# A change to a kernel

A Trainium2 kernel in Tile for eight cores. Each change is traced through the code before it is run; then its result is given, and at the end why.

## The inputs

From the reference program:

~~~python
D_MODEL = 1024
BATCH = 1
SEQ = 2048
DEPTH = 1
CONV_CH = 512
CONV_WIDTH = 31
N_HEADS = 8
N_KV_HEADS = 2
HEAD_DIM = 64
WINDOW = 128
ATTN_BLOCK = 128
N_GROUPS = 4
EXPERTS_PER_GROUP = 8
N_EXPERTS = N_GROUPS * EXPERTS_PER_GROUP
EXPERT_TOP_K = 2
D_FF_EXPERT = 512
MOE_BLOCK = 128
NORM_EPS = 1e-6
Q_DIM = N_HEADS * HEAD_DIM
KV_DIM = N_KV_HEADS * HEAD_DIM
IN_COLS = 2 * CONV_CH + Q_DIM + 2 * KV_DIM + 2 * D_MODEL
kernel_name = "hybrid_conv_swa_sink_alibi_hiermoe"
_drawn_inputs = setup_float32
def setup_float32(seed: int = 0) -> dict:
    key = jax.random.key(0)
    ks = jax.random.split(key, 24)
    f32 = jnp.float32
    def nrm(k, shape, scale):
        return jax.random.normal(k, shape, f32) * scale
    L = DEPTH
    return {
        "x": jax.random.normal(ks[0], (BATCH, SEQ, D_MODEL), f32),
        "g_mix": 1.0 + nrm(ks[1], (L, D_MODEL), 0.02),
        "w_in": nrm(ks[2], (L, D_MODEL, IN_COLS), D_MODEL ** -0.5),
        "w_dw": nrm(ks[3], (L, CONV_WIDTH, 1, CONV_CH), CONV_WIDTH ** -0.5),
        "b_dw": nrm(ks[4], (L, CONV_CH), 0.02),
        "ln_conv_g": 1.0 + nrm(ks[5], (L, CONV_CH), 0.02),
        "ln_conv_b": nrm(ks[6], (L, CONV_CH), 0.02),
        "sinks": nrm(ks[7], (L, N_HEADS), 0.5),
        "w_conv_out": nrm(ks[8], (L, CONV_CH, D_MODEL), CONV_CH ** -0.5),
        "w_attn_out": nrm(ks[9], (L, Q_DIM, D_MODEL), Q_DIM ** -0.5),
        "w_out": nrm(ks[10], (L, D_MODEL, D_MODEL), D_MODEL ** -0.5),
        "g_ffn": 1.0 + nrm(ks[11], (L, D_MODEL), 0.02),
        "w_group": nrm(ks[12], (L, D_MODEL, N_GROUPS), D_MODEL ** -0.5),
        "b_group": nrm(ks[13], (L, N_GROUPS), 0.01),
        "w_expert": nrm(ks[14], (L, D_MODEL, N_EXPERTS), D_MODEL ** -0.5),
        "b_expert": nrm(ks[15], (L, N_EXPERTS), 0.01),
        "w_gate": nrm(ks[16], (L, N_EXPERTS, D_MODEL, D_FF_EXPERT), D_MODEL ** -0.5),
        "w_up": nrm(ks[17], (L, N_EXPERTS, D_MODEL, D_FF_EXPERT), D_MODEL ** -0.5),
        "w_down": nrm(ks[18], (L, N_EXPERTS, D_FF_EXPERT, D_MODEL), D_FF_EXPERT ** -0.5),
        "g_final": 1.0 + nrm(ks[19], (D_MODEL,), 0.02),
    }
def setup_float32(seed=0):
    import zlib
    import numpy as np
    out = dict(_drawn_inputs(seed))
    spreads = {}
    factors = {'g_mix': 3.146,
     'ln_conv_g': 10.199,
     'ln_conv_b': 11.262,
     'sinks': 37.742,
     'b_group': 24.378,
     'b_expert': 18.337,
     'g_final': 8.059,
     'b_dw': 6.489,
     'g_ffn': 4.526}
    for name, (base, spread) in spreads.items():
        noise = np.random.default_rng([zlib.crc32(name.encode()), seed]).standard_normal(out[name].shape)
        drawn = base * np.exp(spread * noise) if base else spread * noise
        out[name] = __import__('jax').numpy.asarray(drawn.astype(out[name].dtype))
    for name, factor in factors.items():
        out[name] = (out[name] * factor).astype(out[name].dtype)
    return out
def setup_inputs():
    return {k: jnp.asarray(v).astype(jnp.bfloat16) for k, v in setup_float32(0).items()}
~~~

## The kernel

This version passes the check below.

~~~python
import ml_dtypes
import numpy as np
import concourse.bass as bass
from concourse import mybir
F32 = mybir.dt.float32
F32R = mybir.dt.float32r
BF = mybir.dt.bfloat16
I32 = mybir.dt.int32
U32 = mybir.dt.uint32
AF = mybir.ActivationFunctionType
ALU = mybir.AluOpType
AX = mybir.AxisListType
ET = mybir.EngineType
GROUPS = [list(range(8))]
EPS = 1e-6
MAXB = 20
def input_shard_spec():
    return {}
def _consts():
    c = {}
    c["ident"] = np.eye(128, dtype=np.float32)
    q = np.arange(128)[:, None]
    k = np.arange(256)[None, :]
    rel = 128 + q - k
    ok = (rel >= 0) & (rel < 128)
    slopes = np.array([2.0 ** (-(h + 1)) for h in range(8)], np.float32)
    bias = np.where(ok[:, None, :], -slopes[None, :, None] * rel[:, None, :].astype(np.float32), np.float32(-1e30))
    c["bias"] = np.ascontiguousarray(bias.astype(ml_dtypes.bfloat16))
    fl = np.zeros((8, 128, 2), np.float32)
    fl[1:, :, 0] = 1.0
    fl[0, :, 1] = -1e30
    c["flags"] = fl
    c["triu"] = np.triu(np.ones((128, 128), np.float32), 1)
    io = np.zeros((128, 160), np.float32)
    io[:, :128] = np.arange(128)[None]
    io[:, 128] = np.arange(128)
    io[:, 132:148] = np.arange(16)[None]
    c["iota"] = io
    return c
def kernel(tc, ins, outs):
    nc = tc.nc
    out = outs[0]
    V, S, G, T = nc.vector, nc.scalar, nc.gpsimd, nc.tensor
    consts = {k: nc.inline_tensor(v, name="cst_" + k) for k, v in _consts().items()}
    x = ins["x"][0]
    pid = nc.sync.partition_id()
    pidg = nc.gpsimd.partition_id()
    XE = nc.dram_tensor("xe_all", [2048, 1024], BF)
    Y = nc.dram_tensor("y_part", [2048, 1024], BF)
    from contextlib import ExitStack
    with ExitStack() as st:
        per = st.enter_context(tc.tile_pool(name="per", bufs=1))
        ps = st.enter_context(tc.tile_pool(name="ps", bufs=2, space=bass.MemoryType.PSUM))
        def psum(shape, dt=F32, tag="mm", bufs=None):
            return ps.tile(shape, dt, tag=tag, name=tag, bufs={"mm": 5, "tr": 2, "sm": 1}[tag])
        identf = per.tile([128, 128], F32, name="identf")
        nc.sync.dma_start(out=identf[:], in_=consts["ident"][:, :])
        identb = per.tile([128, 128], BF, name="identb")
        V.tensor_copy(identb[:], identf[:])
        onesf = per.tile([128, 128], F32, name="onesf")
        V.memset(onesf[:], 1.0)
        onesr = per.tile([128, 128], F32R, name="onesr")
        V.tensor_scalar(onesr[:], onesf[:], 1.0 / 512, 0.0, op0=ALU.mult, op1=ALU.add)
        neghalf = per.tile([128, 4], F32, name="neghalf")
        V.memset(neghalf[:], -0.5)
        xo = per.tile([128, 2, 1024], BF, name="xo")
        h = per.tile([128, 2, 1024], F32, name="h")
        iot = per.tile([128, 160], F32, name="iot")
        nc.scalar.dma_start(out=iot[:], in_=consts["iota"][:, :])
        def rsqrt_mean(ssum, n, name, pool):
            ms = pool.tile([128, 1], F32, name=name + "_ms", tag="rsq_ms", bufs=3)
            V.tensor_scalar(ms[:], ssum, 1.0 / n, EPS, op0=ALU.mult, op1=ALU.add)
            rs = pool.tile([128, 1], F32, name=name + "_rs", tag="rsq_rs", bufs=3)
            G.tensor_tensor(rs[:], ms[:], neghalf[:, 0:1], op=ALU.pow)
            return rs
        def row_bcast(dst, rs, pool):
            dg = pool.tile([128, 128], F32, name="dg", tag="dg", bufs=2)
            V.tensor_scalar_mul(dg[:], identf[:], rs)
            T.matmul(dst, onesf[:], dg[:], start=True, stop=True)
        ew = st.enter_context(tc.tile_pool(name="ew", bufs=1))
        wgt = ew.tile([128, 4, 8, 512], BF, name="wgt")
        wut = ew.tile([128, 4, 8, 512], BF, name="wut")
        wdt = ew.tile([128, 4, 4, 1024], BF, name="wdt")
        def load_expert(e):
            nc.sync.dma_start(out=wgt[:, e], in_=ins["w_gate"][0, bass.ds(pid + 8 * e, 1)].rearrange("o (k p) n -> p (o k) n", p=128))
            nc.sync.dma_start(out=wut[:, e], in_=ins["w_up"][0, bass.ds(pid + 8 * e, 1)].rearrange("o (k p) n -> p (o k) n", p=128))
            nc.sync.dma_start(out=wdt[:, e], in_=ins["w_down"][0, bass.ds(pid + 8 * e, 1)].rearrange("o (k p) n -> p (o k) n", p=128))
        with ExitStack() as mx:
            mp = mx.enter_context(tc.tile_pool(name="mp", bufs=1))
            wp = mx.enter_context(tc.tile_pool(name="wp", bufs=3))
            X0 = ExitStack()
            xp = X0.enter_context(tc.tile_pool(name="xp", bufs=1))
            xh = xp.tile([128, 1024], BF, name="xh")
            nc.sync.dma_start(out=xh[:], in_=x[bass.ds((pid * 256 + 1920) % 2048, 128), :])
            for j in range(2):
                nc.sync.dma_start(out=xo[:, j, :], in_=x[bass.ds(pid * 256 + j * 128, 128), :])
            w_in = ins["w_in"][0].rearrange("(k p) n -> p k n", p=128)
            def load_w(c0, src=None):
                w = wp.tile([128, 8, 256], BF, tag="win", name="win")
                nc.sync.dma_start(out=w[:], in_=(w_in if src is None else src)[:, :, c0:c0 + 256])
                return w
            vecs = {}
            def load_cols(name, n):
                tb = mp.tile([128, n], BF, name=name + "_b")
                nc.scalar.dma_start(out=tb[:], in_=ins[name][0].rearrange("(k p) -> p k", p=128))
                t = mp.tile([128, n], F32, name=name + "_f")
                V.tensor_copy(t[:], tb[:])
                vecs[name] = t
            load_cols("g_mix", 8)
            flg = mp.tile([128, 2], F32, name="flg")
            nc.sync.dma_start(out=flg[:], in_=consts["flags"][bass.ds(pid, 1), :, :].rearrange("o p f -> p (o f)"))
            rsb = xp.tile([128, 384], F32, name="rsb")
            prs = psum([128, 384])
            for i, src in enumerate([xh[:], xo[:, 0, :], xo[:, 1, :]]):
                jnk = xp.tile([128, 1024], BF, tag="jnk", name="jnk", bufs=1)
                ss = mp.tile([128, 1], F32, tag="ss", name="ss", bufs=3)
                S.activation(jnk[:], src, AF.Square, accum_out=ss[:])
                rs = rsqrt_mean(ss[:], 1024, "x", mp)
                row_bcast(prs[:, i * 128:(i + 1) * 128], rs[:], mp)
            V.tensor_copy(rsb[:], prs[:])
            xT = [mp.tile([128, 8, 384], BF, name="xT%d" % i) for i in range(2)]
            def split(dst, f32src, idx):
                S.copy(dst[0][idx], f32src)
                V.tensor_tensor(dst[1][idx], f32src, dst[0][idx], op=ALU.subtract)
            for k in range(8):
                pt = psum([128, 384], BF, tag="tr")
                for i, src in enumerate([xh[:, k * 128:(k + 1) * 128], xo[:, 0, k * 128:(k + 1) * 128], xo[:, 1, k * 128:(k + 1) * 128]]):
                    T.transpose(pt[:, i * 128:(i + 1) * 128], src, identb[:])
                t = xp.tile([128, 384], F32, tag="xt", name="xt", bufs=2)
                V.scalar_tensor_tensor(t[:], pt[:], vecs["g_mix"][:, k:k + 1], rsb[:], op0=ALU.mult, op1=ALU.mult)
                split(xT, t[:], (slice(None), k, slice(None)))
            X0.close()
            def proj_fm(dst, w, c0, t0, t1):
                for k in range(8):
                    for l in range(2):
                        T.matmul(dst, w[:, k, c0:c0 + 128], xT[l][:, k, t0:t1], start=(k == 0 and l == 0), stop=(k == 7 and l == 1))
            A = ExitStack()
            ap = A.enter_context(tc.tile_pool(name="ap", bufs=1))
            load_cols("b_dw", 4)
            load_cols("ln_conv_g", 4)
            load_cols("ln_conv_b", 4)
            wdr = ap.tile([31, 512], BF, name="wdr")
            nc.scalar.dma_start(out=wdr[:], in_=ins["w_dw"][0, :, 0, :])
            snk_b = mp.tile([128, 8], BF, name="snk_b")
            nc.scalar.dma_start(out=snk_b[:], in_=ins["sinks"][0:1, :].broadcast_to([128, 8]))
            snk = mp.tile([128, 8], F32, name="snk")
            V.tensor_copy(snk[:], snk_b[:])
            bias = ap.tile([128, 8, 256], BF, name="bias")
            nc.scalar.dma_start(out=bias[:], in_=consts["bias"][:, :, :])
            pw = psum([128, 4, 32], BF, tag="tr")
            for i in range(4):
                T.transpose(pw[:, i, 0:31], wdr[:, i * 128:(i + 1) * 128], identb[0:31, 0:31])
            wdT = mp.tile([128, 4, 32], F32, name="wdT")
            V.tensor_scalar_mul(wdT[:, :, 0:31], pw[:, :, 0:31], 0.5)
            cv = mp.tile([128, 4, 288], F32, name="cv")
            for i2 in range(2):
                wa = load_w(i2 * 256)
                wg = load_w(512 + i2 * 256)
                for i1 in range(2):
                    i = i2 * 2 + i1
                    pa = psum([128, 288])
                    proj_fm(pa[:], wa, i1 * 128, 96, 384)
                    pg = psum([128, 288])
                    proj_fm(pg[:], wg, i1 * 128, 96, 384)
                    th = mp.tile([128, 288], F32, tag="th", name="th", bufs=2)
                    S.activation(th[:], pg[:], AF.Tanh, scale=0.5)
                    V.scalar_tensor_tensor(cv[:, i, :], th[:], 1.0, pa[:], op0=ALU.add, op1=ALU.mult)
                    V.tensor_scalar_mul(cv[:, i, 0:32], cv[:, i, 0:32], flg[:, 0:1])
            qT = ap.tile([128, 4, 256], F32, name="qT")
            for i2 in range(2):
                wq = load_w(1024 + i2 * 256)
                for i1 in range(2):
                    p = psum([128, 256])
                    proj_fm(p[:], wq, i1 * 128, 128, 384)
                    S.copy(qT[:, i2 * 2 + i1, :], p[:])
            wkv = load_w(1536)
            kT = [ap.tile([128, 384], F32, name="kT%d" % i) for i in range(2)]
            p = psum([128, 384])
            proj_fm(p[:], wkv, 0, 0, 384)
            S.copy(kT[0][:], p[:])
            nc.scalar.dma_start(out=kT[1][0:64, :], in_=kT[0][64:128, :])
            nc.scalar.dma_start(out=kT[1][64:128, :], in_=kT[0][0:64, :])
            vt = ap.tile([128, 3, 128], F32, name="vt")
            p = psum([128, 3, 128])
            for i in range(3):
                for k in range(8):
                    for l in range(2):
                        T.matmul(p[:, i, :], xT[l][:, k, i * 128:(i + 1) * 128], wkv[:, k, 128:256], start=(k == 0 and l == 0), stop=(k == 7 and l == 1))
            S.copy(vt[:], p[:])
            atT = [mp.tile([128, 4, 256], BF, name="atT%d" % i) for i in range(2)]
            for b in range(2):
                po = psum([128, 4, 128])
                for m in range(2):
                    sc = ap.tile([128, 4, 256], F32, tag="sc", name="sc", bufs=2)
                    for par in range(2):
                        p = psum([128, 2, 256])
                        o = par * 64
                        for u in range(2):
                            T.matmul(p[:, u, :], qT[o:o + 64, 2 * m + u, b * 128:(b + 1) * 128], kT[m ^ par][o:o + 64, b * 128:b * 128 + 256], start=True, stop=True)
                        V.scalar_tensor_tensor(sc[:, par * 2:par * 2 + 2, :], p[:], 0.125, bias[:, 4 * m + par:4 * m + par + 3:2, :], op0=ALU.mult, op1=ALU.add)
                    if b == 0:
                        G.tensor_scalar(sc[:, :, 0:128], sc[:, :, 0:128], flg[:, 1:2], None, op0=ALU.add)
                    sk = snk[:, 4 * m:4 * m + 4].rearrange("p (u r) -> p r u", r=2)
                    mxx = mp.tile([128, 4], F32, tag="mxx", name="mxx", bufs=2)
                    V.tensor_reduce(mxx[:], sc[:], axis=AX.X, op=ALU.max)
                    v22 = lambda t: t[:].rearrange("p (r u) -> p r u", r=2)
                    V.tensor_tensor(v22(mxx), v22(mxx), sk, op=ALU.max)
                    ng = mp.tile([128, 4], F32, tag="ng", name="ng", bufs=2)
                    V.tensor_scalar_mul(ng[:], mxx[:], -1.0)
                    es = mp.tile([128, 4], F32, tag="es", name="es", bufs=2)
                    V.tensor_tensor(v22(es), sk, v22(ng), op=ALU.add)
                    S.activation(es[:], es[:], AF.Exp)
                    den = mp.tile([128, 4], F32, tag="den", name="den", bufs=2)
                    for hh in range(4):
                        S.activation(sc[:, hh, :], sc[:, hh, :], AF.Exp, bias=ng[:, hh:hh + 1], accum_out=den[:, hh:hh + 1])
                    V.tensor_tensor(den[:], den[:], es[:], op=ALU.add)
                    V.reciprocal(den[:], den[:])
                    V.tensor_tensor(sc[:], sc[:], den[:].unsqueeze(2).broadcast_to([128, 4, 256]), op=ALU.mult)
                    pT = ap.tile([128, 2, 4, 128], F32, tag="pT", name="pT", bufs=1)
                    for kh in range(2):
                        pp = psum([128, 4, 128], F32, tag="tr")
                        for hh in range(4):
                            T.transpose(pp[:, hh, :], sc[:, hh, kh * 128:(kh + 1) * 128], identf[:])
                        S.copy(pT[:, kh, :, :], pp[:])
                    for par in range(2):
                        for kh in range(2):
                            T.matmul(po[par * 64:par * 64 + 64, m * 2:m * 2 + 2, :], vt[:, b + kh, m * 64:m * 64 + 64],
                                     pT[:, kh, par * 2:par * 2 + 2, :], start=(kh == 0), stop=(kh == 1))
                ao = mp.tile([128, 4, 128], F32, tag="ao", name="ao", bufs=1)
                S.copy(ao[:], po[:])
                split(atT, ao[:], (slice(None), slice(None), slice(b * 128, b * 128 + 128)))
            A.close()
            thc = mp.tile([128, 8, 256], F32, name="thc")
            tha = mp.tile([128, 8, 256], F32, name="tha")
            for c0, dst in ((1792, thc), (2816, tha)):
                for f2 in range(4):
                    w = load_w(c0 + f2 * 256)
                    for f1 in range(2):
                        pg = psum([128, 256])
                        proj_fm(pg[:], w, f1 * 128, 128, 384)
                        S.activation(dst[:, f2 * 2 + f1, :], pg[:], AF.Tanh, scale=0.5)
            B = ExitStack()
            bq = B.enter_context(tc.tile_pool(name="bq", bufs=1))
            wao = bq.tile([128, 4, 1024], BF, name="wao")
            nc.sync.dma_start(out=wao[:], in_=ins["w_attn_out"][0].rearrange("(k p) n -> p k n", p=128))
            wco = bq.tile([128, 4, 1024], BF, name="wco")
            nc.sync.dma_start(out=wco[:], in_=ins["w_conv_out"][0].rearrange("(k p) n -> p k n", p=128))
            for e in range(4):
                load_expert(e)
            def out_proj(w, src, f, th):
                po = psum([128, 256])
                for k in range(4):
                    for l in range(2):
                        T.matmul(po[:], w[:, k, f * 128:(f + 1) * 128], src[l][:, k, :], start=(k == 0 and l == 0), stop=(k == 3 and l == 1))
                V.scalar_tensor_tensor(th[:, f, :], th[:, f, :], 1.0, po[:], op0=ALU.add, op1=ALU.mult)
            for f in range(8):
                out_proj(wao, atT, f, tha)
            y = mp.tile([128, 4, 256], F32, name="y")
            for i in range(4):
                V.tensor_scalar(y[:, i, :], cv[:, i, 2:258], wdT[:, i, 0:1], vecs["b_dw"][:, i:i + 1], op0=ALU.mult, op1=ALU.add)
                for j in range(1, 31):
                    V.scalar_tensor_tensor(y[:, i, :], cv[:, i, 2 + j:258 + j], wdT[:, i, j:j + 1], y[:, i, :], op0=ALU.mult, op1=ALU.add)
            yr = bq.tile([128, 4, 256], F32R, tag="yr", name="yr")
            for i in range(4):
                S.copy(yr[:, i, :], y[:, i, :])
            pm = psum([128, 256])
            for i in range(4):
                T.matmul(pm[:], onesr[:], yr[:, i, :], start=(i == 0), stop=(i == 3))
            sq = bq.tile([128, 4, 256], F32R, tag="yr", name="sq")
            for i in range(4):
                V.tensor_tensor(y[:, i, :], y[:, i, :], pm[:], op=ALU.subtract)
                S.activation(sq[:, i, :], y[:, i, :], AF.Square)
            pv = psum([128, 2, 2], tag="sm")
            for b in range(2):
                for i in range(4):
                    T.matmul(pv[:, b, :], sq[:, i, b * 128:(b + 1) * 128], onesr[:, 0:2], start=(i == 0), stop=(i == 3))
            prb = psum([128, 256])
            for b in range(2):
                rs = rsqrt_mean(pv[:, b, 0:1], 1, "ln", mp)
                row_bcast(prb[:, b * 128:(b + 1) * 128], rs[:], mp)
            cT = [bq.tile([128, 4, 256], BF, name="cT%d" % i) for i in range(2)]
            for i in range(4):
                z = mp.tile([128, 256], F32, tag="z", name="z", bufs=2)
                V.tensor_tensor(z[:], y[:, i, :], prb[:], op=ALU.mult)
                V.tensor_scalar(z[:], z[:], vecs["ln_conv_g"][:, i:i + 1], vecs["ln_conv_b"][:, i:i + 1], op0=ALU.mult, op1=ALU.add)
                th = mp.tile([128, 256], F32, tag="th", name="th2", bufs=2)
                S.activation(th[:], z[:], AF.Tanh, scale=0.5)
                V.scalar_tensor_tensor(th[:], th[:], 1.0, z[:], op0=ALU.add, op1=ALU.mult)
                split(cT, th[:], (slice(None), i, slice(None)))
            mTv = thc[:].rearrange("p f t -> p (f t)").bitcast(BF).rearrange("p (f l t) -> p f l t", l=2, t=256)
            for f in range(8):
                out_proj(wco, cT, f, thc)
                m = mp.tile([128, 256], F32, tag="z", name="m", bufs=2)
                V.scalar_tensor_tensor(m[:], thc[:, f, :], 0.5, tha[:, f, :], op0=ALU.mult, op1=ALU.add)
                S.copy(mTv[:, f, 0, :], m[:])
                V.tensor_tensor(mTv[:, f, 1, :], m[:], mTv[:, f, 0, :], op=ALU.subtract)
            w_out = ins["w_out"][0].rearrange("(k p) n -> p k n", p=128)
            wo = [wp.tile([128, 8, 256], BF, tag="win" if n < 3 else "win3", name="wo%d" % n, bufs=3 if n < 3 else 1) for n in range(4)]
            for n in range(4):
                nc.sync.dma_start(out=wo[n][:], in_=w_out[:, :, n * 256:(n + 1) * 256])
            for b in range(2):
                for n in range(4):
                    p = psum([128, 256])
                    for k in range(8):
                        for l in range(2):
                            T.matmul(p[:], mTv[:, k, l, b * 128:(b + 1) * 128], wo[n][:, k, :], start=(k == 0 and l == 0), stop=(k == 7 and l == 1))
                    V.scalar_tensor_tensor(h[:, b, n * 256:(n + 1) * 256], p[:], 0.5, xo[:, b, n * 256:(n + 1) * 256], op0=ALU.mult, op1=ALU.add)
            B.close()
        with ExitStack() as rx:
            rp = rx.enter_context(tc.tile_pool(name="rp", bufs=1))
            zt = rp.tile([128, 2048], BF, name="zt")
            G.memset(zt[:], 0.0)
            for i in range(8):
                nc.scalar.dma_start(out=Y[i * 256:(i + 1) * 256, :].rearrange("(p a) d -> p (a d)", p=128), in_=zt[:])
            gfn = rp.tile([128, 1024], BF, name="gfn")
            nc.scalar.dma_start(out=gfn[:], in_=ins["g_ffn"][0:1, :].broadcast_to([128, 1024]))
            gfl = rp.tile([128, 1024], BF, name="gfl")
            nc.scalar.dma_start(out=gfl[:], in_=ins["g_final"][:].unsqueeze(0).broadcast_to([128, 1024]))
            wrb = rp.tile([128, 8, 36], BF, name="wrb")
            nc.scalar.dma_start(out=wrb[:, :, 0:4], in_=ins["w_group"][0].rearrange("(k p) n -> p k n", p=128))
            nc.scalar.dma_start(out=wrb[:, :, 4:36], in_=ins["w_expert"][0].rearrange("(k p) n -> p k n", p=128))
            wr = rp.tile([128, 8, 36], F32, name="wr")
            V.tensor_copy(wr[:], wrb[:])
            brb = rp.tile([128, 36], BF, name="brb")
            nc.scalar.dma_start(out=brb[:, 0:4], in_=ins["b_group"][0:1, :].broadcast_to([128, 4]))
            nc.scalar.dma_start(out=brb[:, 4:36], in_=ins["b_expert"][0:1, :].broadcast_to([128, 32]))
            triu = rp.tile([128, 128], BF, name="triu")
            triuf = rp.tile([128, 128], F32, name="triuf")
            nc.scalar.dma_start(out=triuf[:], in_=consts["triu"][:, :])
            V.tensor_copy(triu[:], triuf[:])
            onesb = rp.tile([128, 128], BF, name="onesb")
            V.memset(onesb[:], 1.0)
            XEv = [XE[b * 1024:(b + 1) * 1024, :] for b in range(2)]
            meta = rp.tile([128, 8, 4], F32, name="meta")
            xe = rp.tile([128, 2, 1024], BF, name="xe")
            for b in range(2):
                jnk = rp.tile([128, 1024], F32, tag="jnk2", name="jnk2", bufs=1)
                ss = rp.tile([128, 1], F32, tag="ss2", name="ss2", bufs=2)
                S.activation(jnk[:], h[:, b, :], AF.Square, accum_out=ss[:])
                rs = rsqrt_mean(ss[:], 1024, "h", rp)
                xn = rp.tile([128, 1024], F32, tag="xn", name="xn", bufs=1)
                V.scalar_tensor_tensor(xn[:], h[:, b, :], rs[:], gfn[:], op0=ALU.mult, op1=ALU.mult)
                S.copy(xe[:, b, :], xn[:])
                with tc.collective(replica_groups=GROUPS, shared_outs=[XEv[b]], sems=1) as cc:
                    inc = cc.remote_dma_broadcast_einops(XEv[b], xe[:, b, :], remote_sem=cc.sems[0], repeat="R p d -> S (R p) d")
                    cc.wait_inc(cc.sems[0], inc, acquire=[XEv[b]])
                pl = psum([128, 36], tag="sm")
                xnT = rp.tile([128, 8, 128], F32, tag="xnT", name="xnT", bufs=1)
                for q4 in range(2):
                    pt = psum([128, 4, 128], F32, tag="tr")
                    for k in range(4):
                        kk = q4 * 4 + k
                        T.transpose(pt[:, k, :], xn[:, kk * 128:(kk + 1) * 128], identf[:])
                    S.copy(xnT[:, q4 * 4:q4 * 4 + 4, :], pt[:])
                for k in range(8):
                    T.matmul(pl[:], xnT[:, k, :], wr[:, k, :], start=(k == 0), stop=(k == 7))
                L = rp.tile([128, 40], F32, tag="L", name="L", bufs=2)
                V.memset(L[:, 4:8], -1e30)
                V.tensor_tensor(L[:, 0:4], pl[:, 0:4], brb[:, 0:4], op=ALU.add)
                V.tensor_tensor(L[:, 8:40], pl[:, 4:36], brb[:, 4:36], op=ALU.add)
                m8 = rp.tile([128, 8], F32, tag="m8", name="m8", bufs=2)
                i8 = rp.tile([128, 8], U32, tag="i8", name="i8", bufs=2)
                V.max(m8[:], L[:, 0:8])
                V.max_index(i8[:], m8[:], L[:, 0:8])
                sm = rp.tile([128, 16], F32, tag="sm", name="sm", bufs=2)
                V.tensor_scalar_mul(sm[:, 0:1], m8[:, 0:1], -1.0)
                ej = rp.tile([128, 4], F32, tag="ej", name="ej", bufs=2)
                S.activation(ej[:], L[:, 0:4], AF.Exp, bias=sm[:, 0:1], accum_out=sm[:, 1:2])
                V.tensor_copy(sm[:, 2:3], i8[:, 0:1])
                og = rp.tile([128, 4], F32, tag="og", name="og", bufs=2)
                V.tensor_scalar(og[:], iot[:, 0:4], sm[:, 2:3], None, op0=ALU.is_equal)
                e4 = rp.tile([128, 8, 4], F32, tag="e4", name="e4", bufs=2)
                V.tensor_tensor(e4[:], L[:, 8:40].rearrange("p (g e) -> p e g", g=4), og[:].unsqueeze(1).broadcast_to([128, 8, 4]), op=ALU.mult)
                ei = rp.tile([128, 8], F32, tag="ei", name="ei", bufs=2)
                V.tensor_reduce(ei[:], e4[:], axis=AX.X, op=ALU.add)
                t8 = rp.tile([128, 8], F32, tag="t8", name="t8", bufs=2)
                j8 = rp.tile([128, 8], U32, tag="j8", name="j8", bufs=2)
                V.max(t8[:], ei[:])
                V.max_index(j8[:], t8[:], ei[:])
                V.tensor_copy(sm[:, 4:6], j8[:, 0:2])
                V.tensor_tensor(sm[:, 6:7], t8[:, 1:2], t8[:, 0:1], op=ALU.subtract)
                S.activation(sm[:, 7:8], sm[:, 6:7], AF.Exp)
                V.scalar_tensor_tensor(sm[:, 8:9], sm[:, 7:8], 1.0, sm[:, 1:2], op0=ALU.add, op1=ALU.mult)
                V.reciprocal(sm[:, 9:10], sm[:, 8:9])
                V.tensor_tensor(sm[:, 10:11], sm[:, 9:10], sm[:, 7:8], op=ALU.mult)
                wa_ = rp.tile([128, 8], F32, tag="wa_", name="wa_", bufs=2)
                V.tensor_scalar(wa_[:], iot[:, 0:8], sm[:, 4:5], sm[:, 9:10], op0=ALU.is_equal, op1=ALU.mult)
                wb_ = rp.tile([128, 8], F32, tag="wb_", name="wb_", bufs=2)
                V.tensor_scalar(wb_[:], iot[:, 0:8], sm[:, 5:6], sm[:, 10:11], op0=ALU.is_equal, op1=ALU.mult)
                V.tensor_tensor(meta[:, :, b * 2], wa_[:], wb_[:], op=ALU.add)
                V.tensor_copy(meta[:, :, b * 2 + 1], sm[:, 2:3].broadcast_to([128, 8]))
            mr = rp.tile([128, 8, 4], F32, name="mr")
            with tc.collective(replica_groups=GROUPS, shared_outs=[mr[:]], sems=1) as cc:
                i0 = cc.remote_dma_broadcast_einops(mr[:], meta[:], remote_sem=cc.sems[0], rearrange="R p S f -> S p R f")
                cc.wait_inc(cc.sems[0], i0, acquire=[mr[:]])
            wgv = mr[:].rearrange("p r (j f) -> p f j r", j=2)
            w16 = rp.tile([128, 16], F32, name="w16")
            g16 = rp.tile([128, 16], F32, name="g16")
            V.tensor_copy(w16[:].rearrange("p (j r) -> p j r", j=2), wgv[:, 0])
            V.tensor_copy(g16[:].rearrange("p (j r) -> p j r", j=2), wgv[:, 1])
            sel = rp.tile([128, 16], F32, name="sel")
            V.tensor_scalar(sel[:], w16[:], 0.0, None, op0=ALU.is_gt)
            M = rp.tile([128, 4, 16], F32, name="M")
            for e in range(4):
                V.scalar_tensor_tensor(M[:, e, :], g16[:], float(e), sel[:], op0=ALU.is_equal, op1=ALU.mult)
            Mf = M[:].rearrange("p e t -> p (e t)")
            Mb = rp.tile([128, 64], BF, name="Mb")
            V.tensor_copy(Mb[:], Mf)
            pr_ = psum([128, 2, 64], tag="sm")
            T.matmul(pr_[:, 0, :], triu[:], Mb[:], start=True, stop=True)
            T.matmul(pr_[:, 1, :], onesb[:], Mb[:], start=True, stop=True)
            tot = rp.tile([128, 64], F32, name="tot")
            V.tensor_copy(tot[:], pr_[:, 1, :])
            zer = rp.tile([128, 64], F32, name="zer")
            G.memset(zer[:], 0.0)
            cum = rp.tile([128, 64], F32, name="cum")
            V.tensor_tensor_scan(cum[:], tot[:], zer[:], 0.0, ALU.add, ALU.add)
            cnt = rp.tile([128, 4], F32, name="cnt")
            V.tensor_reduce(cnt[:], tot[:].rearrange("p (e t) -> p e t", e=4), axis=AX.X, op=ALU.add)
            off = rp.tile([128, 4], F32, name="off")
            V.tensor_tensor(off[:], cnt[:], cum[:].rearrange("p (e t) -> p e t", e=4)[:, :, 15], op=ALU.subtract)
            rank = rp.tile([128, 64], F32, name="rank")
            V.tensor_tensor(rank[:], cum[:], tot[:], op=ALU.subtract)
            V.tensor_tensor(rank[:], rank[:], pr_[:, 0, :], op=ALU.add)
            P1 = rp.tile([128, 64], F32, name="P1")
            for e in range(4):
                V.tensor_scalar(rank[:, e * 16:e * 16 + 16], rank[:, e * 16:e * 16 + 16], off[:, e:e + 1], 10000.0, op0=ALU.add, op1=ALU.add)
            V.scalar_tensor_tensor(P1[:], Mf, -10000.0, rank[:], op0=ALU.mult, op1=ALU.add)
            info = rp.tile([128, 16, 8], BF, name="info")
            G.tensor_copy(info[:, :, 0], iot[:, 132:148])
            G.tensor_copy(info[:, :, 1], iot[:, 128:129].broadcast_to([128, 16]))
            G.memset(info[:, :, 2], 1.0)
            G.tensor_copy(info[:, :, 3], w16[:])
            G.tensor_tensor(info[:, :, 4], w16[:], info[:, :, 3], op=ALU.subtract)
            BX = ExitStack()
            bp = BX.enter_context(tc.tile_pool(name="bp", bufs=2))
            def block(pos_ap, wsl):
                oh = bp.tile([128, 16, 128], BF, name="oh")
                V.tensor_tensor(oh[:], iot[:, 0:128].unsqueeze(1).broadcast_to([128, 16, 128]), pos_ap.unsqueeze(2).broadcast_to([128, 16, 128]), op=ALU.is_equal)
                pi = psum([128, 8], tag="sm")
                for t in range(16):
                    T.matmul(pi[:, 0:5], oh[:, t, :], info[:, t, 0:5], start=(t == 0), stop=(t == 15))
                si = bp.tile([128, 8], F32, name="si", bufs=4)
                V.tensor_copy(si[:, 0:5], pi[:, 0:5])
                V.scalar_tensor_tensor(si[:, 5:6], si[:, 0:1], 128.0, si[:, 1:2], op0=ALU.mult, op1=ALU.add)
                V.tensor_scalar(si[:, 6:7], si[:, 2:3], -4096.0, 4096.0, op0=ALU.mult, op1=ALU.add)
                V.tensor_tensor(si[:, 6:7], si[:, 6:7], si[:, 5:6], op=ALU.add)
                V.tensor_tensor(si[:, 7:8], si[:, 3:4], si[:, 4:5], op=ALU.add)
                V.tensor_scalar_mul(si[:, 7:8], si[:, 7:8], 0.5)
                ui = bp.tile([128, 2], U32, name="ui", bufs=4)
                V.tensor_copy(ui[:], si[:, 5:7])
                xg = bp.tile([128, 1024], BF, name="xg", bufs=3)
                G.indirect_dma_start(out=xg[:], out_offset=None, in_=XE[:, :], in_offset=bass.IndirectOffsetOnAxis(ap=ui[:, 0:1], axis=0))
                xgT = bp.tile([128, 8, 128], BF, name="xgT")
                pt = psum([128, 8, 128], BF, tag="tr")
                for k in range(8):
                    T.transpose(pt[:, k, :], xg[:, k * 128:(k + 1) * 128], identb[:])
                V.tensor_copy(xgT[:], pt[:])
                pg = psum([128, 512])
                pu = psum([128, 512])
                for k in range(8):
                    T.matmul(pg[:], xgT[:, k, :], wsl(wgt, k, 0), start=(k == 0), stop=(k == 7))
                for k in range(8):
                    T.matmul(pu[:], xgT[:, k, :], wsl(wut, k, 0), start=(k == 0), stop=(k == 7))
                th = bp.tile([128, 512], F32, name="thm")
                S.activation(th[:], pg[:], AF.Tanh, scale=0.5)
                V.scalar_tensor_tensor(th[:], th[:], 1.0, pg[:], op0=ALU.add, op1=ALU.mult)
                hm = bp.tile([128, 512], BF, name="hm")
                V.tensor_tensor(hm[:], th[:], pu[:], op=ALU.mult)
                ph = psum([128, 4, 128], BF, tag="tr")
                for k in range(4):
                    T.transpose(ph[:, k, :], hm[:, k * 128:(k + 1) * 128], identb[:])
                hT = bp.tile([128, 4, 128], BF, name="hT")
                S.copy(hT[:], ph[:])
                ys = bp.tile([128, 1024], BF, name="ys")
                for n in range(2):
                    py = psum([128, 512])
                    for k in range(4):
                        T.matmul(py[:], hT[:, k, :], wsl(wdt, k, n), start=(k == 0), stop=(k == 3))
                    S.activation(ys[:, n * 512:(n + 1) * 512], py[:], AF.Copy, scale=si[:, 7:8])
                G.indirect_dma_start(out=Y[:, :], out_offset=bass.IndirectOffsetOnAxis(ap=ui[:, 1:2], axis=0), in_=ys[:], in_offset=None, bounds_check=2047, oob_is_err=False)
            def dyn(ev):
                return lambda w, k, n: w[:, bass.ds(ev, 1), k, n * 512:(n + 1) * 512]
            for e in range(4):
                block(P1[:, e * 16:e * 16 + 16], lambda w, k, n, e=e: w[:, e, k, n * 512:(n + 1) * 512])
            nbi = rp.tile([128, 4], I32, name="nbi")
            nbf = rp.tile([128, 4], F32, name="nbf")
            V.tensor_scalar(nbf[:], cnt[:], 1.0 / 128, 0.49609375 - 1.0, op0=ALU.mult, op1=ALU.add)
            V.tensor_scalar_max(nbf[:], nbf[:], 0.0)
            V.tensor_copy(nbi[:], nbf[:])
            V.tensor_copy(nbf[:], nbi[:])
            nbc = rp.tile([128, 4], F32, name="nbc")
            V.tensor_tensor_scan(nbc[:], nbf[:], zer[:, 0:4], 0.0, ALU.add, ALU.add)
            xof = rp.tile([128, 4], F32, name="xof")
            V.tensor_tensor(xof[:], nbc[:], nbf[:], op=ALU.subtract)
            V.tensor_scalar(xof[:], xof[:], 128.0, -128.0 + 10000.0, op0=ALU.mult, op1=ALU.add)
            ge = rp.tile([128, 64], F32, name="ge")
            V.scalar_tensor_tensor(ge[:], P1[:], 128.0, Mf, op0=ALU.is_ge, op1=ALU.mult)
            PX = rp.tile([128, 64], F32, name="PX")
            for e in range(4):
                V.scalar_tensor_tensor(PX[:, e * 16:e * 16 + 16], P1[:, e * 16:e * 16 + 16], xof[:, e:e + 1], ge[:, e * 16:e * 16 + 16], op0=ALU.add, op1=ALU.mult)
            pos = rp.tile([128, 16], F32, name="pos")
            V.tensor_reduce(pos[:], PX[:].rearrange("p (e t) -> p t e", e=4), axis=AX.X, op=ALU.add)
            V.tensor_scalar_add(pos[:], pos[:], -10000.0)
            bef = rp.tile([128, 32], F32, name="bef")
            V.memset(bef[:], 0.0)
            for e in range(3):
                V.scalar_tensor_tensor(bef[:, 0:MAXB], iot[:, 0:MAXB], nbc[:, e:e + 1], bef[:, 0:MAXB], op0=ALU.is_ge, op1=ALU.add)
            V.tensor_copy(bef[:, 31:32], nbc[:, 3:4])
            bei = rp.tile([128, 32], I32, name="bei")
            V.tensor_copy(bei[:], bef[:])
            posb = rp.tile([128, 16], F32, name="posb")
            def extra(b):
                ev = nc.values_load(bei[0:1, b:b + 1], engines=[ET.PE], min_val=0, max_val=3)
                pb = bp.tile([128, 16], F32, name="pb")
                V.tensor_scalar_add(pb[:], pos[:], -128.0 * b)
                block(pb[:], dyn(ev))
            for b in range(2):
                extra(b)
            nx = nc.values_load(bei[0:1, 31:32], min_val=0, max_val=MAXB)
            with tc.If(nx > 2):
                for b in range(2, 4):
                    extra(b)
                V.tensor_scalar_add(posb[:], pos[:], -128.0 * 4)
                with tc.For_i(4, nx, 1) as i:
                    ev = nc.values_load(bei[0:1, bass.ds(i, 1)], engines=[ET.PE], min_val=0, max_val=3)
                    block(posb[:], dyn(ev))
                    V.tensor_scalar_add(posb[:], posb[:], -128.0)
            BX.close()
            fp = rx.enter_context(tc.tile_pool(name="fp", bufs=1))
            mo = fp.tile([128, 2, 1024], BF, name="mo")
            fin = fp.tile([128, 2, 1024], BF, name="fin")
            ev_ = [fp.tile([128, 8, 1024], BF, name="every%d" % b) for b in range(2)]
            for b in range(2):
                Yv = Y[b * 1024:(b + 1) * 1024, :]
                with tc.collective(replica_groups=GROUPS, shared_outs=[mo[:, b, :]], shared_ins=[Yv], sems=1) as cc:
                    inc = cc.remote_dma_broadcast_einops(mo[:, b, :], Yv, remote_sem=cc.sems[0], reduce="R (S p) d -> S p d", op=ALU.add)
                    cc.wait_inc(cc.sems[0], inc, acquire=[mo[:, b, :]], acquire_for_writing=[Yv])
            for b in range(2):
                V.tensor_tensor(h[:, b, :], h[:, b, :], mo[:, b, :], op=ALU.add)
                jnk = rp.tile([128, 1024], F32, tag="jnk2", name="jnk2", bufs=1)
                ss = rp.tile([128, 1], F32, tag="ss2", name="ss2", bufs=2)
                S.activation(jnk[:], h[:, b, :], AF.Square, accum_out=ss[:])
                rs = rsqrt_mean(ss[:], 1024, "f", rp)
                V.scalar_tensor_tensor(fin[:, b, :], h[:, b, :], rs[:], gfl[:], op0=ALU.mult, op1=ALU.mult)
                with tc.collective(replica_groups=GROUPS, shared_outs=[ev_[b][:]], sems=1) as cc:
                    inc = cc.remote_dma_broadcast_einops(ev_[b][:], fin[:, b, :], remote_sem=cc.sems[0], repeat="R p f -> S p R f")
                    cc.wait_inc(cc.sems[0], inc, acquire=[ev_[b][:]])
                nc.sync.dma_start(out=out[0].rearrange("(r j p) d -> j p r d", j=2, p=128)[b], in_=ev_[b][:])
~~~

## The check

Each version is built for the chip and then run in the instruction-level simulator with its race detector on. The run must end, and the outputs must be finite and agree with the reference within bounds. A version can fail by a data race, a semaphore race, a deadlock, NaN or inf, wrong values, a read of memory that it has not written, or a refusal by the build. The simulator fills memory that was never written with NaN and refuses most reads of bytes that still belong to an earlier tile. Tile gives a tile its slot at its first write; tiles of one tag take their slots in the order in which the code first writes them, while other ready work may be reordered; a deadlock over slots is found when the kernel is built. The race detector takes semaphore waits and drains, with what follows from them, as order. Queue order serves between TensorE's matmuls and transposes, except in the row-tile case below; on another engine it does not order a compute instruction's write after an earlier compute instruction's read, whatever the distance. It also counts as data races, when nothing orders them, two engines on one PSUM bank and 32-partition quadrant, reads included; two matmuls from different row tiles of one tiling mode into one bank and quadrant; and two Pool instructions in which different Q7 cores both read or both write the same 16 partitions, the cores being counted from each operand's start partition. A wait on an engine's compute instruction covers its earlier compute instructions. Most reads of SBUF or PSUM bytes last written under another tensor's name are refused, padding included.

## Change 1, to the kernel above

~~~diff
--- before.py
+++ after.py
@@ -81,23 +81,56 @@
         wgt = ew.tile([128, 4, 8, 512], BF, name="wgt")
         wut = ew.tile([128, 4, 8, 512], BF, name="wut")
         wdt = ew.tile([128, 4, 4, 1024], BF, name="wdt")
-        def load_expert(e):
-            nc.sync.dma_start(out=wgt[:, e], in_=ins["w_gate"][0, bass.ds(pid + 8 * e, 1)].rearrange("o (k p) n -> p (o k) n", p=128))
-            nc.sync.dma_start(out=wut[:, e], in_=ins["w_up"][0, bass.ds(pid + 8 * e, 1)].rearrange("o (k p) n -> p (o k) n", p=128))
-            nc.sync.dma_start(out=wdt[:, e], in_=ins["w_down"][0, bass.ds(pid + 8 * e, 1)].rearrange("o (k p) n -> p (o k) n", p=128))
+        pieces = []
+        for e in range(4):
+            for t_, nm, w_ in ((wgt, "w_gate", 8), (wut, "w_up", 8), (wdt, "w_down", 4)):
+                for hf in range(2):
+                    lo, hi = hf * w_ // 2, (hf + 1) * w_ // 2
+                    pieces.append((t_[:, e, lo:hi], nm, e, lo * 128, hi * 128))
+        def pump(n):
+            for _ in range(n):
+                if pieces:
+                    dst, nm, e, lo, hi = pieces.pop(0)
+                    nc.sync.dma_start(out=dst, in_=ins[nm][0, bass.ds(pid + 8 * e, 1), lo:hi].rearrange("o (k p) n -> p (o k) n", p=128))
+        zt = per.tile([128, 1024], BF, name="zt")
+        gfn = per.tile([128, 1024], BF, name="gfn")
+        gfl = per.tile([128, 1024], BF, name="gfl")
+        wrb = per.tile([128, 8, 36], BF, name="wrb")
+        wr = per.tile([128, 8, 36], F32, name="wr")
+        brb = per.tile([128, 36], BF, name="brb")
+        triu = per.tile([128, 128], BF, name="triu")
+        triuf = per.tile([128, 128], F32, name="triuf")
+        onesb = per.tile([128, 128], BF, name="onesb")
+        G.memset(zt[:], 0.0)
+        G.memset(onesb[:], 1.0)
+        def late_consts():
+            nc.sync.dma_start(out=gfn[:], in_=ins["g_ffn"][0:1, :].broadcast_to([128, 1024]))
+            nc.sync.dma_start(out=gfl[:], in_=ins["g_final"][:].unsqueeze(0).broadcast_to([128, 1024]))
+            nc.sync.dma_start(out=wrb[:, :, 0:4], in_=ins["w_group"][0].rearrange("(k p) n -> p k n", p=128))
+            nc.sync.dma_start(out=wrb[:, :, 4:36], in_=ins["w_expert"][0].rearrange("(k p) n -> p k n", p=128))
+            nc.sync.dma_start(out=brb[:, 0:4], in_=ins["b_group"][0:1, :].broadcast_to([128, 4]))
+            nc.sync.dma_start(out=brb[:, 4:36], in_=ins["b_expert"][0:1, :].broadcast_to([128, 32]))
+            nc.sync.dma_start(out=triuf[:], in_=consts["triu"][:, :])
+            G.tensor_copy(wr[:], wrb[:])
+            G.tensor_copy(triu[:], triuf[:])
+        def zero_fill():
+            for i in range(16):
+                nc.sync.dma_start(out=Y[i * 128:(i + 1) * 128, :], in_=zt[:])
         with ExitStack() as mx:
+            mx.enter_context(tc.manual_schedule(engines={ET.SP}))
             mp = mx.enter_context(tc.tile_pool(name="mp", bufs=1))
             wp = mx.enter_context(tc.tile_pool(name="wp", bufs=3))
             X0 = ExitStack()
             xp = X0.enter_context(tc.tile_pool(name="xp", bufs=1))
             xh = xp.tile([128, 1024], BF, name="xh")
-            nc.sync.dma_start(out=xh[:], in_=x[bass.ds((pid * 256 + 1920) % 2048, 128), :])
             for j in range(2):
                 nc.sync.dma_start(out=xo[:, j, :], in_=x[bass.ds(pid * 256 + j * 128, 128), :])
+            nc.sync.dma_start(out=xh[:], in_=x[bass.ds((pid * 256 + 1920) % 2048, 128), :])
             w_in = ins["w_in"][0].rearrange("(k p) n -> p k n", p=128)
-            def load_w(c0, src=None):
+            def load_w(c0, src=None, n=0):
                 w = wp.tile([128, 8, 256], BF, tag="win", name="win")
                 nc.sync.dma_start(out=w[:], in_=(w_in if src is None else src)[:, :, c0:c0 + 256])
+                pump(n)
                 return w
             vecs = {}
             def load_cols(name, n):
@@ -109,26 +142,28 @@
             load_cols("g_mix", 8)
             flg = mp.tile([128, 2], F32, name="flg")
             nc.sync.dma_start(out=flg[:], in_=consts["flags"][bass.ds(pid, 1), :, :].rearrange("o p f -> p (o f)"))
-            rsb = xp.tile([128, 384], F32, name="rsb")
-            prs = psum([128, 384])
-            for i, src in enumerate([xh[:], xo[:, 0, :], xo[:, 1, :]]):
-                jnk = xp.tile([128, 1024], BF, tag="jnk", name="jnk", bufs=1)
-                ss = mp.tile([128, 1], F32, tag="ss", name="ss", bufs=3)
-                S.activation(jnk[:], src, AF.Square, accum_out=ss[:])
-                rs = rsqrt_mean(ss[:], 1024, "x", mp)
-                row_bcast(prs[:, i * 128:(i + 1) * 128], rs[:], mp)
-            V.tensor_copy(rsb[:], prs[:])
             xT = [mp.tile([128, 8, 384], BF, name="xT%d" % i) for i in range(2)]
             def split(dst, f32src, idx):
                 S.copy(dst[0][idx], f32src)
                 V.tensor_tensor(dst[1][idx], f32src, dst[0][idx], op=ALU.subtract)
-            for k in range(8):
-                pt = psum([128, 384], BF, tag="tr")
-                for i, src in enumerate([xh[:, k * 128:(k + 1) * 128], xo[:, 0, k * 128:(k + 1) * 128], xo[:, 1, k * 128:(k + 1) * 128]]):
-                    T.transpose(pt[:, i * 128:(i + 1) * 128], src, identb[:])
-                t = xp.tile([128, 384], F32, tag="xt", name="xt", bufs=2)
-                V.scalar_tensor_tensor(t[:], pt[:], vecs["g_mix"][:, k:k + 1], rsb[:], op0=ALU.mult, op1=ALU.mult)
-                split(xT, t[:], (slice(None), k, slice(None)))
+            for srcs, lo, hi in (([xo[:, 0], xo[:, 1]], 128, 384), ([xh], 0, 128)):
+                n = hi - lo
+                prs = psum([128, n])
+                for i, src in enumerate(srcs):
+                    jnk = xp.tile([128, 1024], BF, tag="jnk", name="jnk", bufs=1)
+                    ss = mp.tile([128, 1], F32, tag="ss", name="ss", bufs=3)
+                    S.activation(jnk[:], src[:, :], AF.Square, accum_out=ss[:])
+                    rs = rsqrt_mean(ss[:], 1024, "x", mp)
+                    row_bcast(prs[:, i * 128:(i + 1) * 128], rs[:], mp)
+                rsb = xp.tile([128, n], F32, name="rsb%d" % lo)
+                V.tensor_copy(rsb[:], prs[:])
+                for k in range(8):
+                    pt = psum([128, n], BF, tag="tr")
+                    for i, src in enumerate(srcs):
+                        T.transpose(pt[:, i * 128:(i + 1) * 128], src[:, k * 128:(k + 1) * 128], identb[:])
+                    t = xp.tile([128, n], F32, tag="xt%d" % lo, name="xt", bufs=2)
+                    V.scalar_tensor_tensor(t[:], pt[:], vecs["g_mix"][:, k:k + 1], rsb[:], op0=ALU.mult, op1=ALU.mult)
+                    split(xT, t[:], (slice(None), k, slice(lo, hi)))
             X0.close()
             def proj_fm(dst, w, c0, t0, t1):
                 for k in range(8):
@@ -152,20 +187,6 @@
                 T.transpose(pw[:, i, 0:31], wdr[:, i * 128:(i + 1) * 128], identb[0:31, 0:31])
             wdT = mp.tile([128, 4, 32], F32, name="wdT")
             V.tensor_scalar_mul(wdT[:, :, 0:31], pw[:, :, 0:31], 0.5)
-            cv = mp.tile([128, 4, 288], F32, name="cv")
-            for i2 in range(2):
-                wa = load_w(i2 * 256)
-                wg = load_w(512 + i2 * 256)
-                for i1 in range(2):
-                    i = i2 * 2 + i1
-                    pa = psum([128, 288])
-                    proj_fm(pa[:], wa, i1 * 128, 96, 384)
-                    pg = psum([128, 288])
-                    proj_fm(pg[:], wg, i1 * 128, 96, 384)
-                    th = mp.tile([128, 288], F32, tag="th", name="th", bufs=2)
-                    S.activation(th[:], pg[:], AF.Tanh, scale=0.5)
-                    V.scalar_tensor_tensor(cv[:, i, :], th[:], 1.0, pa[:], op0=ALU.add, op1=ALU.mult)
-                    V.tensor_scalar_mul(cv[:, i, 0:32], cv[:, i, 0:32], flg[:, 0:1])
             qT = ap.tile([128, 4, 256], F32, name="qT")
             for i2 in range(2):
                 wq = load_w(1024 + i2 * 256)
@@ -229,32 +250,43 @@
                 ao = mp.tile([128, 4, 128], F32, tag="ao", name="ao", bufs=1)
                 S.copy(ao[:], po[:])
                 split(atT, ao[:], (slice(None), slice(None), slice(b * 128, b * 128 + 128)))
-            A.close()
+            cv = mp.tile([128, 4, 288], F32, name="cv")
+            for i2 in range(2):
+                wa = load_w(i2 * 256, n=1)
+                wg = load_w(512 + i2 * 256, n=1)
+                for i1 in range(2):
+                    i = i2 * 2 + i1
+                    pa = psum([128, 288])
+                    proj_fm(pa[:], wa, i1 * 128, 96, 384)
+                    pg = psum([128, 288])
+                    proj_fm(pg[:], wg, i1 * 128, 96, 384)
+                    th = mp.tile([128, 288], F32, tag="th", name="th", bufs=2)
+                    S.activation(th[:], pg[:], AF.Tanh, scale=0.5)
+                    V.scalar_tensor_tensor(cv[:, i, :], th[:], 1.0, pa[:], op0=ALU.add, op1=ALU.mult)
+                    V.tensor_scalar_mul(cv[:, i, 0:32], cv[:, i, 0:32], flg[:, 0:1])
             thc = mp.tile([128, 8, 256], F32, name="thc")
             tha = mp.tile([128, 8, 256], F32, name="tha")
+            late_consts()
             for c0, dst in ((1792, thc), (2816, tha)):
                 for f2 in range(4):
-                    w = load_w(c0 + f2 * 256)
+                    w = load_w(c0 + f2 * 256, n=2)
                     for f1 in range(2):
                         pg = psum([128, 256])
                         proj_fm(pg[:], w, f1 * 128, 128, 384)
                         S.activation(dst[:, f2 * 2 + f1, :], pg[:], AF.Tanh, scale=0.5)
+            A.close()
             B = ExitStack()
             bq = B.enter_context(tc.tile_pool(name="bq", bufs=1))
             wao = bq.tile([128, 4, 1024], BF, name="wao")
             nc.sync.dma_start(out=wao[:], in_=ins["w_attn_out"][0].rearrange("(k p) n -> p k n", p=128))
             wco = bq.tile([128, 4, 1024], BF, name="wco")
             nc.sync.dma_start(out=wco[:], in_=ins["w_conv_out"][0].rearrange("(k p) n -> p k n", p=128))
-            for e in range(4):
-                load_expert(e)
             def out_proj(w, src, f, th):
                 po = psum([128, 256])
                 for k in range(4):
                     for l in range(2):
                         T.matmul(po[:], w[:, k, f * 128:(f + 1) * 128], src[l][:, k, :], start=(k == 0 and l == 0), stop=(k == 3 and l == 1))
                 V.scalar_tensor_tensor(th[:, f, :], th[:, f, :], 1.0, po[:], op0=ALU.add, op1=ALU.mult)
-            for f in range(8):
-                out_proj(wao, atT, f, tha)
             y = mp.tile([128, 4, 256], F32, name="y")
             for i in range(4):
                 V.tensor_scalar(y[:, i, :], cv[:, i, 2:258], wdT[:, i, 0:1], vecs["b_dw"][:, i:i + 1], op0=ALU.mult, op1=ALU.add)
@@ -287,6 +319,15 @@
                 S.activation(th[:], z[:], AF.Tanh, scale=0.5)
                 V.scalar_tensor_tensor(th[:], th[:], 1.0, z[:], op0=ALU.add, op1=ALU.mult)
                 split(cT, th[:], (slice(None), i, slice(None)))
+            for f in range(8):
+                out_proj(wao, atT, f, tha)
+            w_out = ins["w_out"][0].rearrange("(k p) n -> p k n", p=128)
+            wo = [wp.tile([128, 8, 256], BF, tag="win" if n < 3 else "win3", name="wo%d" % n, bufs=3 if n < 3 else 1) for n in range(4)]
+            for n in range(4):
+                nc.sync.dma_start(out=wo[n][:], in_=w_out[:, :, n * 256:(n + 1) * 256])
+                pump(1)
+            pump(24)
+            zero_fill()
             mTv = thc[:].rearrange("p f t -> p (f t)").bitcast(BF).rearrange("p (f l t) -> p f l t", l=2, t=256)
             for f in range(8):
                 out_proj(wco, cT, f, thc)
@@ -294,10 +335,6 @@
                 V.scalar_tensor_tensor(m[:], thc[:, f, :], 0.5, tha[:, f, :], op0=ALU.mult, op1=ALU.add)
                 S.copy(mTv[:, f, 0, :], m[:])
                 V.tensor_tensor(mTv[:, f, 1, :], m[:], mTv[:, f, 0, :], op=ALU.subtract)
-            w_out = ins["w_out"][0].rearrange("(k p) n -> p k n", p=128)
-            wo = [wp.tile([128, 8, 256], BF, tag="win" if n < 3 else "win3", name="wo%d" % n, bufs=3 if n < 3 else 1) for n in range(4)]
-            for n in range(4):
-                nc.sync.dma_start(out=wo[n][:], in_=w_out[:, :, n * 256:(n + 1) * 256])
             for b in range(2):
                 for n in range(4):
                     p = psum([128, 256])
@@ -308,28 +345,6 @@
             B.close()
         with ExitStack() as rx:
             rp = rx.enter_context(tc.tile_pool(name="rp", bufs=1))
-            zt = rp.tile([128, 2048], BF, name="zt")
-            G.memset(zt[:], 0.0)
-            for i in range(8):
-                nc.scalar.dma_start(out=Y[i * 256:(i + 1) * 256, :].rearrange("(p a) d -> p (a d)", p=128), in_=zt[:])
-            gfn = rp.tile([128, 1024], BF, name="gfn")
-            nc.scalar.dma_start(out=gfn[:], in_=ins["g_ffn"][0:1, :].broadcast_to([128, 1024]))
-            gfl = rp.tile([128, 1024], BF, name="gfl")
-            nc.scalar.dma_start(out=gfl[:], in_=ins["g_final"][:].unsqueeze(0).broadcast_to([128, 1024]))
-            wrb = rp.tile([128, 8, 36], BF, name="wrb")
-            nc.scalar.dma_start(out=wrb[:, :, 0:4], in_=ins["w_group"][0].rearrange("(k p) n -> p k n", p=128))
-            nc.scalar.dma_start(out=wrb[:, :, 4:36], in_=ins["w_expert"][0].rearrange("(k p) n -> p k n", p=128))
-            wr = rp.tile([128, 8, 36], F32, name="wr")
-            V.tensor_copy(wr[:], wrb[:])
-            brb = rp.tile([128, 36], BF, name="brb")
-            nc.scalar.dma_start(out=brb[:, 0:4], in_=ins["b_group"][0:1, :].broadcast_to([128, 4]))
-            nc.scalar.dma_start(out=brb[:, 4:36], in_=ins["b_expert"][0:1, :].broadcast_to([128, 32]))
-            triu = rp.tile([128, 128], BF, name="triu")
-            triuf = rp.tile([128, 128], F32, name="triuf")
-            nc.scalar.dma_start(out=triuf[:], in_=consts["triu"][:, :])
-            V.tensor_copy(triu[:], triuf[:])
-            onesb = rp.tile([128, 128], BF, name="onesb")
-            V.memset(onesb[:], 1.0)
             XEv = [XE[b * 1024:(b + 1) * 1024, :] for b in range(2)]
             meta = rp.tile([128, 8, 4], F32, name="meta")
             xe = rp.tile([128, 2, 1024], BF, name="xe")
~~~

### Trace

1. The diff, hunk by hunk.
- `load_expert` becomes 24 half-size `pieces` sent by `pump(n)`. Tiles `zt, gfn, gfl, wrb, wr, brb, triu, triuf, onesb` move from `rp` to `per`, and `zt` halves to 1024 columns. `late_consts()` and `zero_fill()` are defined.
- `tc.manual_schedule(engines={ET.SP})` covers the `mx` block. The `xo` loads now precede the `xh` load, and `load_w` may pump.
- The norm and transpose prologue runs in two parts: columns 128:384, then 0:128.
- The `cv` projection moves after attention, and `A.close()` moves after the gates.
- `out_proj(wao…)` moves after the LayerNorm. The `wo` loads move ahead of `out_proj(wco…)`, followed by `pump(24)` and `zero_fill()`.
- The old constant block leaves `rp`.

2. Do the pieces cover all expert weights? For `wgt`, `w_ = 8` gives k 0:4 from rows 0:512 and k 4:8 from rows 512:1024. For `wdt`, `w_ = 4` gives rows 0:256 and 256:512. There are 4·3·2 = 24 pieces. Pumps: four `n=1` loads give 4, eight gate loads with `n=2` give 16, and four `wo` loads give 4, which is 24. `pump(24)` finds an empty list. Every byte is written before `block` reads it.

3. Is the split prologue complete? In the first trip n = 256, `prs` columns 0:128 and 128:256 are filled, and `split` writes `slice(128, 384)`. The second trip has n = 128 and `slice(0, 128)`. `xT` is full over 0:384. `rsb128` and `rsb0` have separate names, as do tags `xt128` and `xt0`. `src[:, :]` suits both the `xo[:, 0]` view and the `xh` tile. PSUM widths are 1 KiB or less, inside a bank.

4. Can SP order deadlock? SP runs `xo`, `xh`, `flg`, two `wq`, `wkv`, then `wa, wg` pairs, the constants, eight gate loads, `wao`, `wco`, `wo0..3`, `zero_fill`. The fourth `win` tile needs the first `wq` slot, freed by matmuls that use only earlier SP loads. `wa` for i2 = 0 is that fourth tile. The last gate load waits on the gate three before it. `wo0` to `wo2` wait on gate matmuls, which need nothing later on SP. `wao` needs `ap` closed, and attention uses earlier loads plus ScalarE-queue DMAs. No cycle appears.

5. Who writes the moved constants before their readers? `late_consts` loads `wrb` in two column ranges totalling 36, then `G.tensor_copy(wr[:], wrb[:])`. `brb` is likewise filled 0:4 and 4:36. `onesb` comes from `G.memset`. All are SBUF operands, legal on Pool, and all start at partition 0, so each Q7 core keeps its own 16 partitions. `zero_fill` covers 16·128 = 2048 rows of `Y`. The scatter into `Y` conflicts on the same tensor, so Tile's access tracking supplies its wait.

6. Does any moved compute read too early? `cv` is written before the `y` loop reads columns 2:288. `tha` is written by the gate Tanh, then updated by `out_proj(wao, atT, f, tha)` before `m` reads it. `mTv[:, f]` reuses the bytes of `thc[:, f]` after the `m` instruction reads them, and that loop is untouched. PSUM tags keep their 5, 2 and 1 buffers, eight banks.

7. Is there space? `per` grows while the large weight and projection pools are live. Bytes per partition, with 32-byte padding, follow.
- `per` old: 512 + 256 + 512 + 512 + 32 + 4096 + 8192 + 640 = 14752.
- `per` new: 3·2048 + 576 + 1152 + 96 + 256 + 512 + 256 = 8992. Total 23744.
- `ew`: 3·32768 = 98304.
- `mp`: vectors 256, `flg` 32, `ss` 96, `rsq_*` 192, `dg` 1024, `xT` 12288, `snk` pair 64, `wdT` 512, `cv` 4608, `th` 2304, `atT` 4096, four attention tags 256, `ao` 2048, `thc` and `tha` 16384, `y` 4096, `z` 2048. Total 50304.
- `wp`: 3·4096 + 4096 = 16384.
- `ap`: 1024 + 4096 + 4096 + 3072 + 1536 + 8192 + 4096 = 26112.
- `bq`: 8192 + 8192 + 4096 + 4096 = 24576.

8. The common part is 23744 + 98304 + 50304 + 16384 = 188736. With `ap` it is 214848, and with `bq` it is 213312. The Trainium skill's SBUF page gives 224 KiB active less a 16 KiB descriptor scratch, about 208 KiB, which is 212992. The excesses are 1856 and 320 bytes. The old version had 205856 and 204320, so it fitted.

9. Could `mp` grow only as tiles are first written? Then `y`, `z` and `win3` (10240 bytes) are absent in the `ap` phase, leaving 204608, which fits. In the `bq` phase all three exist while `mp` and `wp` are still open, so 213312 returns. If a pool holds its tags until it closes, the excess remains. The small tiles' padding is about 600 bytes, so without padding the `bq` phase would just fit, but the stated padding applies. The exact builder limit and its reuse inside an open pool are not shown.

10. Is the later phase tight? `rp` loses the moved tiles and `per` gains them, with `zt` smaller, and `ap`, `bq`, `mp` and `wp` are closed by then. It closes well below the limit.

11. Weighing: order, coverage and operand legality all close. The remaining fault is space. The nearly 9 KiB moved into `per` stays live beside `mp`, `wp`, `ew` and first `ap`, then `bq`, and the sums pass 212992 bytes. The forecast is a refusal at build for lack of SBUF. It is held with moderate confidence, because the margin is small and lazy reuse inside a pool could absorb it.

Verdict before the run: the build refuses it (chance of passing: 42 in 100).

### Result

The version was refused by the build.

~~~text
ValueError: Not enough space for pool "ap" with 25.5 kb per partition, max_allocated=0 in MemoryType.SB. There was 23.53125 kb per partition left
Pool allocated at kernel.py:202
~~~

## Trying a fix

Step 8 found this: `ap` asks 25.5 kb, 26112 bytes, with 23.53125 kb, 24096 bytes, left, 2016 short. `bq`, 24576 bytes, would be 480 short. Returning 2048-byte `gfl`, read only by the final norm, to `rp` suffices and keeps the other early loads.

~~~diff
--- before.py
+++ after.py
@@ -95,5 +95,4 @@
         zt = per.tile([128, 1024], BF, name="zt")
         gfn = per.tile([128, 1024], BF, name="gfn")
-        gfl = per.tile([128, 1024], BF, name="gfl")
         wrb = per.tile([128, 8, 36], BF, name="wrb")
         wr = per.tile([128, 8, 36], F32, name="wr")
@@ -106,5 +105,4 @@
         def late_consts():
             nc.sync.dma_start(out=gfn[:], in_=ins["g_ffn"][0:1, :].broadcast_to([128, 1024]))
-            nc.sync.dma_start(out=gfl[:], in_=ins["g_final"][:].unsqueeze(0).broadcast_to([128, 1024]))
             nc.sync.dma_start(out=wrb[:, :, 0:4], in_=ins["w_group"][0].rearrange("(k p) n -> p k n", p=128))
             nc.sync.dma_start(out=wrb[:, :, 4:36], in_=ins["w_expert"][0].rearrange("(k p) n -> p k n", p=128))
@@ -346,4 +344,6 @@
         with ExitStack() as rx:
             rp = rx.enter_context(tc.tile_pool(name="rp", bufs=1))
+            gfl = rp.tile([128, 1024], BF, name="gfl")
+            nc.sync.dma_start(out=gfl[:], in_=ins["g_final"][:].unsqueeze(0).broadcast_to([128, 1024]))
             XEv = [XE[b * 1024:(b + 1) * 1024, :] for b in range(2)]
             meta = rp.tile([128, 8, 4], F32, name="meta")
~~~

The room left becomes 24096 + 2048 = 26144 bytes, which holds `ap` with 32 to spare and `bq` with 1568. The late phase holds the same total, since `gfl` only changes pool. Its load is written before the final norm and waits for the bytes of closed pools. The margin is thin but exact. The larger risk is a slot deadlock or race under the fixed SP order that the refusal hid. Chance of passing: 82 in 100.

The patched version passed the check.

The run confirms the space count: `ap` and `bq` both open, and no slot deadlock or race that the refusal could have hidden showed; the patched version was not run on a chip. The patch cures the fault for the check. It gives up only the early load of `gfl`; the other eight constants stay in `per`. The spare 32 bytes beside `ap` mean that one more padded small tile would use all of it.

## Why change 1 failed

The rule, borne out by the message, is that a pool must fit in what is left per partition when it opens. `per` is open all through `mx`, so each constant moved into it is charged beside `ap` and again beside `bq`. Before the change the constants sat in `rp`, which opens only after `mx` has closed; by the same count 33088 bytes were then left for `ap`.

On a chip. The build refuses this version, so no program exists and nothing reaches a chip.

The trace in hindsight. The forecast of the trace was right. Steps 7 and 8 decided it: the sums 23744, 98304, 50304, 16384 and 26112 all recount.

Step 8 is false in "The excesses are 1856 and 320 bytes": by the message's remainder they are 2016 and 480. It took the round 208 KiB, 212992 bytes, as the capacity, and the message implies 212832 for the counted tiles; what takes the other 160 is not printed.

The result settles step 9's doubt. The space left matches all of `mp` and `wp` being charged when `ap` opens, `y`, `z` and `win3` included, so lazy growth did not save it.

The message names only `ap`, so `bq`'s shortfall was not seen. The patched version opens both pools and passes, which agrees with the count but does not test that shortfall alone.

To carry over. When tiles move from a late pool into one that stays open, add up, at each later pool opening, the full size of every open pool with all its tags, against a limit slightly under 208 KiB.
